# A change to a kernel

A Trainium2 kernel in raw Bass. Each change is traced through the code before it is run; then its result is given, and at the end why.

## The inputs

From the reference program:

~~~python
D_MODEL = 1024
BATCH = 1
SEQ = 256
DEPTH = 2
DEC_BATCH = 8
DEC_SEQ = 4
PAST_LEN = 2048
PAGE_SIZE = 128
CHUNK = 128
A_GROUPS = 8
A_GROUP_DIM = 128
D_A = A_GROUPS * A_GROUP_DIM
D_B = D_MODEL
CONV_W = 31
N_MEM = 256
M_HEADS = 4
M_HEAD_DIM = 256
D_M = M_HEADS * M_HEAD_DIM
PEER_HEADS = 8
PEER_KEY_DIM = 128
PEER_HALF = PEER_KEY_DIM // 2
N_KEYS = 128
N_EXPERTS = N_KEYS * N_KEYS
PEER_TOPK = 16
PEER_BLOCK = 256
EPS = 1e-6
SPLITS = [D_A, 2 * D_A, 2 * D_A + D_B, 2 * D_A + 2 * D_B, 2 * D_A + 2 * D_B + D_M,
          2 * D_A + 2 * D_B + D_M + D_MODEL, 2 * D_A + 2 * D_B + D_M + 2 * D_MODEL]
D_IN = 2 * D_A + 2 * D_B + D_M + 3 * D_MODEL
kernel_name = 'hybrid_sgu_conformer_peer_decoder_step'
_drawn_inputs = setup_inputs
def setup_inputs(seed: int = 0) -> dict:
    key = jax.random.key(seed)
    ks = iter(jax.random.split(key, 40))
    f32 = jnp.float32
    def nrm(shape, scale):
        return jax.random.normal(next(ks), shape, f32) * scale
    def gain(shape):
        return 1.0 + 0.05 * jax.random.normal(next(ks), shape, f32)
    return {
        'x_prompt': nrm((BATCH, SEQ, D_MODEL), 1.0),
        'x_sample': nrm((DEC_BATCH, DEC_SEQ, D_MODEL), 1.0),
        'mem_prompt': nrm((BATCH, N_MEM, D_MODEL), 1.0),
        'cache_mem_k': nrm((DEPTH, DEC_BATCH, N_MEM, M_HEADS, M_HEAD_DIM), 1.0),
        'cache_mem_v': nrm((DEPTH, DEC_BATCH, N_MEM, M_HEADS, M_HEAD_DIM), 1.0),
        'state_conv': nrm((DEPTH, DEC_BATCH, CONV_W - 1, D_B), 0.5),
        'norm_mix_g': gain((DEPTH, D_MODEL)),
        'w_in': nrm((DEPTH, D_MODEL, D_IN), D_MODEL ** -0.5),
        'a_ln_g': gain((DEPTH, D_A)),
        'a_ln_b': nrm((DEPTH, D_A), 0.02),
        'a_ws': nrm((DEPTH, A_GROUPS, CHUNK, CHUNK), 0.5 * CHUNK ** -0.5),
        'a_bs': gain((DEPTH, A_GROUPS, CHUNK)),
        'b_conv_w': nrm((DEPTH, CONV_W, D_B), CONV_W ** -0.5),
        'b_conv_b': nrm((DEPTH, D_B), 0.02),
        'b_ln_g': gain((DEPTH, D_B)),
        'b_ln_b': nrm((DEPTH, D_B), 0.02),
        'mem_norm_g': gain((DEPTH, D_MODEL)),
        'w_mem_k': nrm((DEPTH, D_MODEL, D_M), D_MODEL ** -0.5),
        'w_mem_v': nrm((DEPTH, D_MODEL, D_M), D_MODEL ** -0.5),
        'w_o_a': nrm((DEPTH, D_A, D_MODEL), D_A ** -0.5),
        'w_o_b': nrm((DEPTH, D_B, D_MODEL), D_B ** -0.5),
        'w_o_m': nrm((DEPTH, D_M, D_MODEL), D_M ** -0.5),
        'w_out': nrm((DEPTH, D_MODEL, D_MODEL), 0.5 * D_MODEL ** -0.5),
        'norm_ffn_g': gain((DEPTH, D_MODEL)),
        'peer_wq': nrm((DEPTH, D_MODEL, PEER_HEADS * PEER_KEY_DIM), D_MODEL ** -0.5),
        'peer_keys': nrm((DEPTH, PEER_HEADS, 2, N_KEYS, PEER_HALF), PEER_HALF ** -0.5),
        'peer_u': nrm((DEPTH, N_EXPERTS, D_MODEL), D_MODEL ** -0.5),
        'peer_v': nrm((DEPTH, N_EXPERTS, D_MODEL), (PEER_HEADS * PEER_TOPK) ** -0.5),
        'final_norm_g': gain((D_MODEL,)),
    }
def setup_inputs(seed=0):
    import zlib
    import numpy as np
    out = dict(_drawn_inputs(seed))
    spreads = {}
    factors = {'a_ln_b': 2.787,
     'a_bs': 4.172,
     'b_conv_b': 4.812,
     'b_ln_g': 3.731,
     'b_ln_b': 8.0,
     'norm_ffn_g': 3.812}
    for name, (base, spread) in spreads.items():
        noise = np.random.default_rng([zlib.crc32(name.encode()), seed]).standard_normal(out[name].shape)
        drawn = base * np.exp(spread * noise) if base else spread * noise
        out[name] = __import__('jax').numpy.asarray(drawn.astype(out[name].dtype))
    for name, factor in factors.items():
        out[name] = (out[name] * factor).astype(out[name].dtype)
    return out
~~~

## The kernel

This version passes the check below. Parts that the changes do not touch are left out, as marked.

~~~python
from contextlib import ExitStack
import numpy as np
import concourse.bass as bass
from concourse import mybir
F32 = mybir.dt.float32
U32 = mybir.dt.uint32
ALU = mybir.AluOpType
ACT = mybir.ActivationFunctionType
AX = mybir.AxisListType
P = 128
DEPTH = 2
D = 1024
KB = D // P
T_S = 32
NSEQ, DSEQ = 8, 4
# ... lines 16 to 21 left out
PH, NK, TOPK = 8, 128, 16
# ... lines 23 to 25 left out
COLS = (P, P + T_S)
TB = ((0,), (1, 2))
GROUPS = (4, 5)
STEPS = (8, 10)
# ... lines 30 to 33 left out
SCORE_SLOTS = 10
# ... lines 35 to 39 left out
def items(m):
    if m % 2 == 0:
        kinds = [("glu", 0, 8), ("mk", 0, 1), ("q", 0, 1), ("mk", 1, 2), ("q", 1, 2), ("mk", 2, 3), ("q", 2, 3), ("mk", 3, 4),
# ... lines 43 to 49 stand in the diff
RING = 4
WKIND = [("glu", 8), ("mk", 4), ("mv", 4), ("q", 4), ("va", 4), ("ua", 4), ("mg", 24), ("out", 4), ("wq", 4)]
# ... lines 52 to 56 left out
PER = dict(
    sq=(1, 2), ms=(1, 2), rt=(1, 2), xrow=(1, 2), pe_xt=(2, 3), xnt=(2, 3), head=(1, 1),
    pe_glu=(16, 16), tanh=(8, 8), sig=(8, 8), glu=(8, 8),
    memsq=(1, 0), pe_memsq=(1, 0), memvar=(1, 0), rt_mem=(1, 0), memn=(8, 0), pe_mk=(4, 0), kt=(4, 0), pe_mv=(4, 0), vm=(4, 0),
# ... lines 61 to 81 stand in the diff
    h, across = (3.6, 4.4)[p], (3.5, 4.8)[p]
    kv = 6.9
    def some(name, cost, *numbers):
        return [(f"{name}{i}", cost) for i in numbers]
# ... lines 86 to 92 left out
    if p == 0:
# ... lines 94 to 96 left out
        out += some("va", across, 2, 3) + some("mg", h, 0, 1)
    else:
        out += some("q", h, 0) + S(0) + some("q", h, 1) + S(1) + some("q", h, 2, 3) + T(0) + S(2) + some("va", across, 0)
        out += O(0) + T(1) + S(3) + some("va", across, 1) + O(1) + T(2) + some("va", across, 2) + O(2) + T(3)
# ... lines 101 to 110 stand in the diff
    _at, _place = 0.0, {}
    for _name, _cost in parts(_p):
# ... lines 113 to 122 left out
def emptied(m, name):
    last = TURN[m % 2][name][1]
    kind, i = last.rstrip("0123456789"), int(last[len(last.rstrip("0123456789")):])
    of, k = {"glu": ("glu", i + 1), "mk": ("kt", i + 1), "mv": ("vm", i + 1), "q": ("q", i + 1), "va": ("va", i + 1),
             "ua": ("ua", i + 1), "sg": ("ya", i + 1), "mg": ("mg", i + 1), "out": ("xo", i + 1), "O": ("o", i + 1)}[kind]
# ... lines 128 to 131 left out
def stepper(work):
    head = [next(work, None)]
    def upto(limit):
# ... lines 135 to 141 stand in the diff
            return ctx.enter_context(nc.sbuf_tensor(name, shape, dt))
        def sem(name):
            return ctx.enter_context(nc.semaphore(name))
        S = {name: sem("s_" + name) for name in tuple(PER) + RUN}
# ... lines 146 to 152 stand in the diff
        conv_stored, vn_stored, y_stored = sem("conv_stored"), sem("vn_stored"), sem("y_stored")
        sq_y, ms_y, rt_y = sem("sq_y"), sem("ms_y"), sem("rt_y")
        uv_region = sb("uv", [P, 2 * SLOTS * 2 * D])
# ... lines 156 to 159 left out
        consts = sb("consts", [P, 2 * P + 32 + 16])
        ident, ones = consts[:, 0:P], consts[:, P:2 * P]
        fold = consts[:, 2 * P:2 * P + 32]
        iota16 = consts[:, 2 * P + 32:2 * P + 48]
# ... lines 164 to 170 stand in the diff
        merged_flat = merged[:, :, :].rearrange("p c t -> p (c t)")
        prob = [merged_flat[:, M * i:M * (i + 1)] for i in range(2)]
# ... lines 173 to 184 left out
        sg = sb("sg", [P, 2, COLS[1]])
        rb = sb("rb", [P, COLS[1]])
        taps_s = merged_flat[:, 0:T_S * CONV_W].rearrange("p (n t w) -> p n t w", n=NSEQ, t=DSEQ)
        phase = sb("phase", [P, 4 * D])
        xr = [phase[:, 0:D], phase[0:T_S, D:2 * D]]
# ... lines 190 to 196 stand in the diff
        pqT = phase[:, 0:KB * COLS[1]].rearrange("p (c t) -> p c t", c=KB)
        xnf_s = phase[0:T_S, KB * COLS[1]:KB * COLS[1] + D]
        fing = phase[:, 0:D]
        xnf_p = sb("xnf", [P, D])
        xnf = [xnf_p[:, :], xnf_s]
        xrep = [sb(f"xrep{i}", [P, D]) for i in range(2)]
        scores = sb("scores", [P, SCORE_SLOTS, 256])
# ... lines 204 to 216 left out
        ssq, msq, rt, rstd = (stat[:, 3 * i:3 * i + 3] for i in range(4))
        rsum, rmax, nmax, rinv = (stat[:, 12 + 2 * i:14 + 2 * i] for i in range(4))
        mv = stat[:, 20:26].rearrange("p (t c) -> p t c", t=3)
        bnst = stat[:, 26:38]
        lnv, lrt, lrs = (stat[:, 38 + 2 * i:40 + 2 * i] for i in range(3))
        idx_u = sb("idx_u", [P, 112], U32)
        ids = idx_u[:, 0:32]
        top_i = idx_u[:, 32:64]
        cand_i = idx_u[:, 64:80]
        ab_u = idx_u[:, 80:112]
        bank = [ctx.enter_context(nc.psum_tensor(f"bank{i}", [P, 512], F32)) for i in range(8)]
        vbank, turn, s_bank, t_bank = bank[0:2], bank[2:5], bank[5:7], bank[7]
        block = ctx.enter_context(nc.Block())
        ROWS = (P, T_S)
        def landed(m, kind, i):
            n = ITEM[m, kind, i]
            return w_landed[n % RING], 16 * (n // RING + 1)
# ... lines 234 to 237 left out
        def buf(m, kind, i):
            return ring[ITEM[m, kind, i] % RING]
        @block.sync
        def _(sp):
            def load(m, kind, i):
                n = ITEM[m, kind, i]
                l = m // 2
                if n >= RING:
# ... lines 246 to 255 stand in the diff
                else:
                    r = NW * l + WROW[kind, i]
                    sp.dma_start(to, w_in[P * r:P * (r + 1), :]).then_inc(w_landed[n % RING], 16)
            sp.dma_start(x[:, 0], x_in[:, 0]).then_inc(x_landed[0], 16)
            sp.dma_start(consts[:, :], consts_in).then_inc(consts_landed, 16)
            for m in range(PORTIONS):
                l, p = m // 2, m % 2
                rows_l = slice(P * l, P * (l + 1))
                if p == 0:
# ... lines 265 to 272 stand in the diff
                            sp.wait_ge(S["pe_so"], at("pe_so", m, 0))
                        sp.dma_start(ext_s_flat[:, 0:KB * M], mem_in).then_inc(mem_landed, 16)
                        if m == 0:
                            sp.dma_start(x[:, 1], x_in[:, 1]).then_inc(x_landed[1], 16)
                            sp.dma_start(x[0:T_S, 2], x_in[0:T_S, 2]).then_inc(x_landed[2], 16)
                    if p == 1 and n == 0:
                        sp.wait_ge(S["pe_mv"], at("pe_mv", m, 0))
                        sp.dma_start(ext_s_flat, state_in[rows_l, :]).then_inc(state_landed, 16)
                    if p == 1 and n == 4:
# ... lines 282 to 284 left out
                        sp.dma_start(phase[:, 0:2 * D], memk_out[rows_l, :]).then_inc(k_landed, 16)
                        sp.dma_start(phase[:, 2 * D:4 * D], memv_out[rows_l, :]).then_inc(v_landed, 16)
                    load(*it)
                    kind, i = it[1:]
                    if p == 1 and (kind, i) == ("q", 3):
# ... lines 290 to 292 left out
                        sp.dma_start(convs_out[rows_l, :], ext_s_flat).then_inc(conv_stored, 16)
                    if p == 0 and (kind, i) == ("mv", 2):
                        sp.wait_ge(S["kt"], at("kt", m, 4))
                        sp.dma_start(memk_out[rows_l, :], phase[:, 0:2 * D]).then_inc(k_stored, 16)
                    if p == 0 and (kind, i) == ("va", 3):
                        sp.wait_ge(S["vm"], at("vm", m, 4))
                        sp.dma_start(memv_out[rows_l, :], phase[:, 2 * D:4 * D]).then_inc(v_stored, 16)
# ... lines 300 to 312 stand in the diff
            sp.dma_start(y_out[:, 0:D], y_rows_buf[0]).then_inc(y_stored, 16)
            sp.wait_ge(y_rows, 2)
            sp.dma_start(y_out[0:T_S, 2 * D:3 * D], y_rows_buf[2]).then_inc(y_stored, 16)
# ... lines 316 to 320 left out
            sp.wait_ge(vn_stored, DEPTH * 16)
            sp.wait_ge(y_stored, 16 * TILES)
        @block.gpsimd
        def _(pool):
# ... lines 325 to 335 left out
            def mixing(m):
# ... lines 337 to 348 left out
                if p:
# ... lines 350 to 352 left out
                    nc.gpsimd.memset(ext_s_flat[:, 0:256 * NSEQ], 0.0).then_inc(S["seq_zero"], 1)
# ... lines 354 to 369 stand in the diff
                if p:
                    nc.gpsimd.affine_select(out=wsS, in_=wsS, compare_op=ALU.is_ge, fill=0.0, base=0,
                                            pattern=[[0, KB], [1, T_S]], channel_multiplier=-1).then_inc(S["ws_masked"], 1)
# ... lines 373 to 384 left out
        def _(act):
            def A(out, in_, func, name, bias=0.0, scale=1.0, accum=None):
                ins = nc.scalar.activation(out, in_, func, bias=bias, scale=scale, **({} if accum is None else {"accum_out": accum}))
                return ins.then_inc(S[name], 1)
            def mixing(m):
# ... lines 390 to 423 left out
                def mv(i):
# ... lines 425 to 431 left out
                def weigh(h):
                    act.wait_ge(S["nm"], at("nm", m, h + 1))
                    if h >= 2:
                        act.wait_ge(S["pe_pt"], at("pe_pt", m, h - 1))
                    A(prob[h % 2], s_bank[h % 2][:, 0:M], ACT.Exp, "pexp", bias=nmax[:, h % 2:h % 2 + 1], scale=HD ** -0.5,
                      accum=rsum[:, h % 2:h % 2 + 1])
# ... lines 438 to 447 left out
                def va(i):
                    act.wait_ge(S["pe_va"], at("pe_va", m, i + 1))
# ... lines 450 to 459 left out
                    ins.then_inc(S["va"], 1)
# ... lines 461 to 505 left out
                else:
# ... lines 507 to 510 left out
                    weigh(1)
                    yield from q(3)
                    yield from turned(0)
                    yield from mixed(0)
                    yield from turned(1)
                    yield place["S3"]
                    va(0)
                    weigh(2)
                    yield place["va1"]
                    va(1)
                    yield from mixed(1)
                    yield from turned(2)
                    weigh(3)
# ... lines 524 to 535 left out
                act.wait_ge(S["lnv"], at("lnv", m, 1))
# ... lines 537 to 539 left out
                if p:
                    yield place["sv7"]
                    act.wait_ge(S["pe_so"], at("pe_so", m, NSEQ))
# ... lines 543 to 547 left out
                def gates(first, last):
                    for c in range(first, last):
                        yield place[f"mg{c + 1 if c % 8 == 0 else c}"]
                        act.wait_ge(S["pe_proj"], at("pe_proj", m, c + 1))
                        if c >= 2:
                            act.wait_ge(S["mg"], at("mg", m, c - 1))
                        A(sg[:, c % 2, 0:nt], dense(m, f"mg{c}")[:, 0:nt], ACT.Tanh, "gsig", scale=0.5)
                yield from gates(0, 8)
                for i in range(4):
                    yield place[f"ua{i}"]
                    act.wait_ge(S["pe_ua"], at("pe_ua", m, i + 1))
# ... lines 559 to 562 left out
                if p:
                    act.wait_ge(vn_stored, 16 * (l + 1))
# ... lines 565 to 579 left out
                for i, t in enumerate(tiles):
                    r = ROWS[i]
                    act.wait_ge(S["ms_f"], at("ms_f", m, i + 1))
                    A(rt[0:r, t:t + 1], msq[0:r, t:t + 1], ACT.Sqrt, "rt_f")
                yield place["tr2"]
                for i in range(2):
                    act.wait_ge(S["pe_xt2"], at("pe_xt2", m, i + 1))
                    A(xnT[:, 4 * i:4 * i + 4, 0:P], turn[i][:, :].rearrange("p (k t) -> p k t", k=4), ACT.Copy, "xnt2")
                if p:
                    act.wait_ge(S["pe_xt2"], at("pe_xt2", m, 3))
                    A(xnT[:, :, P:P + T_S], turn[2][:, 0:256].rearrange("p (k t) -> p k t", k=8), ACT.Copy, "xnt2")
                def score(k):
                    yield place[f"sc{k}"]
                    n = FIRST[m] + k
                    act.wait_ge(S["pe_sc"], at("pe_sc", m, k + 1))
                    if n >= SCORE_SLOTS:
                        act.wait_ge(S["cmax"], n - SCORE_SLOTS + 1)
                    A(scores[:, n % SCORE_SLOTS], s_bank[k % 2][:, 0:256], ACT.Copy, "score")
                for i in range(4):
                    yield place[f"wq{i}"]
                    act.wait_ge(S["pe_wq"], at("pe_wq", m, i + 1))
                    A(pqT[:, 2 * i:2 * i + 2, 0:nt], two(turn[i % 3], nt), ACT.Copy, "pq")
                    if i == 1:
                        yield from score(0)
                for k in range(1, STEPS[p]):
                    yield from score(k)
            def repeat_rows(gg, i):
                m, t, _, r0 = GROUP[gg]
                if i == 0:
                    act.wait_ge(S["xfrow"], at("xfrow", m + 1, 0))
# ... lines 610 to 635 left out
            act.wait_ge(consts_landed, 16)
# ... lines 637 to 661 left out
        def _(dve):
            V = nc.vector
            def mixing(m):
# ... lines 665 to 709 left out
                for c in range(KB):
# ... lines 711 to 731 left out
                    if p == 0 and c == 4:
# ... lines 733 to 735 left out
                        for k in range(KB):
                            V.scalar_tensor_tensor(out=memT[:, k], in0=memT[:, k], scalar=g_mem[:, k:k + 1], in1=rb_mem,
                                                   op0=ALU.mult, op1=ALU.mult).then_inc(S["memn"], 1)
                def att_max(h):
                    j = h % 2
                    yield place[f"S{h}"]
                    dve.wait_ge(S["pe_s"], at("pe_s", m, h + 1))
                    V.tensor_reduce(rmax[:, j:j + 1], s_bank[j][:, 0:M], AX.X, ALU.max)
                    dve.drain()
                    V.tensor_scalar(nmax[:, j:j + 1], rmax[:, j:j + 1], -HD ** -0.5, None, ALU.mult).then_inc(S["nm"], 1)
                def att_norm(h):
# ... lines 747 to 749 left out
                    dve.drain()
                    V.tensor_scalar(prob[j], prob[j], rinv[:, j:j + 1], None, ALU.mult).then_inc(S["p"], 1)
# ... lines 752 to 754 left out
                def max_sample(j):
                    dve.wait_ge(S["pe_sk"], at("pe_sk", m, 4 * j + 4))
                    V.tensor_reduce(rmax[:, j:j + 1], s_bank[j][:, 0:M], AX.X, ALU.max)
                    dve.drain()
                    V.tensor_scalar(nmax[:, j:j + 1], rmax[:, j:j + 1], -HD ** -0.5, None, ALU.mult).then_inc(S["nm_s"], 1)
                def norm_sample(j):
                    dve.wait_ge(S["pexp_s"], at("pexp_s", m, j + 1))
                    V.reciprocal(rinv[:, j:j + 1], rsum[:, j:j + 1])
                    dve.drain()
                    V.tensor_scalar(prob[j], prob[j], rinv[:, j:j + 1], None, ALU.mult).then_inc(S["p_s"], 1)
# ... lines 765 to 789 left out
                else:
                    dve.drain()
                    ys = yB[:, :, P:nt]
                    V.tensor_tensor(ys, ys, conv_b.unsqueeze(2).to_broadcast([P, KB, T_S]), ALU.add).then_inc(S["conv_s"], 1)
# ... lines 794 to 799 left out
                    yield from beside("q3", 2)
                    att_norm(1)
                    yield from att_max(2)
                    yield from beside("va0", 2)
                    yield from beside("T1", 1)
                    att_norm(2)
                    yield from att_max(3)
                    yield from beside("va1", 2)
                    yield from beside("T2", 1)
                    yield from beside("va2", 2)
                    att_norm(3)
                    for n in range(5):
# ... lines 812 to 820 left out
                for t in range(1 + p):
                    r = ROWS[t]
                    dve.wait_ge(S["va"], at("va", m, 4))
                    for i in range(2):
                        V.bn_stats(bnst[0:r, 6 * i:6 * i + 6], vn[t][:, 512 * i:512 * (i + 1)])
                    dve.drain()
                    V.bn_aggr(mv[0:r, t], bnst[0:r, :])
                    dve.drain()
# ... lines 829 to 831 left out
                ins.then_inc(S["lnv"], 1)
                if p:
                    yield from beside("sv0", 1)
# ... lines 835 to 846 stand in the diff
                    for c in range(first, last):
                        yield place[f"mg{c + 1 if c % 8 == 0 else c}"]
                        dve.wait_ge(S["pe_proj"], at("pe_proj", m, c + 1))
                        dve.wait_ge(S["gsig"], at("gsig", m, c + 1))
                        gate_c, out = sg[:, c % 2, 0:nt], merged[:, c % KB, 0:nt]
                        own = dense(m, f"mg{c}")[:, 256:256 + nt]
                        if c < KB:
                            V.scalar_tensor_tensor(out=out, in0=gate_c, scalar=1.0, in1=own, op0=ALU.add, op1=ALU.mult).then_inc(S["mg"], 1)
                        else:
                            V.scalar_tensor_tensor(out=gate_c, in0=gate_c, scalar=1.0, in1=own, op0=ALU.add, op1=ALU.mult)
# ... lines 857 to 863 stand in the diff
                    if i == 1:
                        yield from beside("ua3", 2)
                    yield place[f"sg{i}"]
                    conv(2)
                    dve.wait_ge(S["pe_sgu"], at("pe_sgu", m, i + 1))
                    dve.wait_ge(S["ua"], at("ua", m, i + 1))
                    u = yMA[:, 2 * i:2 * i + 2, 0:nt]
                    V.tensor_tensor(u, u, two(dense(m, f"sg{i}"), nt), ALU.mult).then_inc(S["ya"], 1)
# ... lines 872 to 875 left out
                V.scalar_tensor_tensor(out=yB[:, :, 0:nt], in0=s_bank[0][:, 0:nt].unsqueeze(1).to_broadcast([P, KB, nt]), scalar=-1.0 / D,
                                       in1=yB[:, :, 0:nt], op0=ALU.mult, op1=ALU.add).then_inc(S["cd"], 1)
# ... lines 878 to 880 left out
                V.tensor_scalar(rb[:, 0:nt], t_bank[:, 0:nt], 1.0 / D, EPS, ALU.mult, ALU.add).then_inc(S["cvar"], 1)
                dve.wait_ge(S["rt_c"], at("rt_c", m, 1))
                V.reciprocal(rb[:, 0:nt], rb[:, 0:nt])
                dve.drain()
                V.tensor_tensor(yB[:, :, 0:nt], yB[:, :, 0:nt], rb[:, 0:nt].unsqueeze(1).to_broadcast([P, KB, nt]), ALU.mult).then_inc(S["cn"], 1)
                yield from gated(13, 24, 0)
                for i in range(4):
                    yield place[f"out{i}"]
                    dve.wait_ge(S["pe_out"], at("pe_out", m, i + 1))
                    xs, got = x[:, p, 256 * i:256 * (i + 1)], dense(m, f"out{i}")
                    ins = V.scalar_tensor_tensor(out=xs, in0=got[:, 0:256], scalar=0.5, in1=xs, op0=ALU.mult, op1=ALU.add)
                    if p:
                        for g in range(4):
                            xs = x[0:T_S, 2, 256 * i + 64 * g:256 * i + 64 * (g + 1)]
                            ins = V.scalar_tensor_tensor(out=xs, in0=got[32 * g:32 * (g + 1), 256:320], scalar=0.5, in1=xs,
                                                         op0=ALU.mult, op1=ALU.add)
                    ins.then_inc(S["xo"], 1)
                for i, t in enumerate(tiles):
# ... lines 899 to 912 stand in the diff
                dve.drain()
                V.max_index(idx[:, 0:8], vals[:, 0:8], src)
                V.match_replace(scratch, vals[:, 0:8], src, NEG)
                dve.drain()
                V.max(vals[:, 8:16], scratch)
                dve.drain()
                V.max_index(idx[:, 8:16], vals[:, 8:16], scratch)
            def pick_half(s, half):
                if half == 0:
                    m = next(i for i in range(PORTIONS) if s < FIRST[i + 1])
                    dve.wait_ge(S["score"], at("score", m, s - FIRST[m] + 1))
                    dve.drain()
                top16(top_v[:, 16 * half:16 * half + 16], top_i[:, 16 * half:16 * half + 16],
                      scores[:, s % SCORE_SLOTS, NK * half:NK * (half + 1)], rest[:, NK * half:NK * (half + 1)])
            def pick_pairs():
                dve.drain()
# ... lines 929 to 931 left out
                dve.drain()
                top16(cand_v, cand_i, cand, rest)
                dve.drain()
                V.tensor_scalar(ncmax, cand_v[:, 0:1], -1.0, None, ALU.mult).then_inc(S["cmax"], 1)
            def pick_experts(s, l):
                V.tensor_scalar(ab_u[:, 0:16], cand_i, 4, None, ALU.logical_shift_right)
                V.tensor_scalar(ab_u[:, 16:32], cand_i, 15, None, ALU.bitwise_and)
                dve.drain()
                V.tensor_copy(ab_f, ab_u)
                dve.drain()
# ... lines 942 to 944 left out
                dve.drain()
                for half in range(2):
                    part = oh3[:, 16 * half:16 * half + 16]
                    V.tensor_tensor(part, part, top_if[:, 16 * half:16 * half + 16].unsqueeze(1).to_broadcast([P, 16, 16]), ALU.mult)
                dve.drain()
                V.tensor_reduce(pick_k, oh3, AX.X, ALU.add)
                dve.drain()
                V.scalar_tensor_tensor(out=eid_f, in0=pick_k[:, 0:16], scalar=float(NK), in1=pick_k[:, 16:32], op0=ALU.mult, op1=ALU.add)
                dve.drain()
                V.tensor_scalar(ids[:, 16 * (s % 2):16 * (s % 2) + 16], eid_f, float(NEXP * l), None, ALU.add).then_inc(S["ids"], 1)
            def gates(s):
                dve.wait_ge(S["gexp"], s + 1)
                V.reciprocal(grec, gsum)
                dve.drain()
                V.tensor_scalar(gate[:, 16 * (s % 2):16 * (s % 2) + 16], gexp, grec, None, ALU.mult)
                dve.drain()
# ... lines 961 to 1043 left out
        def _(pe):
            MM = nc.tensor.matmul
# ... lines 1046 to 1073 left out
            def mixing(m):
# ... lines 1075 to 1107 left out
                def mv(i):
# ... lines 1109 to 1153 left out
                def va(i):
# ... lines 1155 to 1254 left out
                def project(c, branch):
                    down(dense(m, f"mg{c}")[:, 256:256 + nt], weights(m, "mg", c), 1, lambda k: branch[:, k, 0:nt]).then_inc(S["pe_proj"], 1)
                def gated(first, last, branch):
                    for c in range(first, last):
                        yield place[f"mg{c}"]
                        gate(c)
                        project(c, branch)
# ... lines 1262 to 1272 left out
                pe.wait_ge(S["o"], at("o", m, 4))
                if p:
# ... lines 1275 to 1281 stand in the diff
                    for b in range(2):
                        ins = down(out[:, 256 * b:256 * b + nt], w, b, tokens)
                    ins.then_inc(S["pe_ua"], 1)
                def spatial(i):
                    yield place[f"sg{i}"]
                    if i == 0:
                        pe.wait_ge(S["ln_done"], at("ln_done", m, 1 + p))
                        pe.wait_ge(S["ws_masked"], at("ws_masked", m, 1 + p))
                    out = bank_for(f"sg{i}")
# ... lines 1291 to 1303 stand in the diff
                yield from ua(2)
                yield from spatial(0)
                yield from ua(3)
# ... lines 1307 to 1336 left out
                for i in range(4):
                    yield place[f"out{i}"]
                    w, out = weights(m, "out", i), bank_for(f"out{i}")
                    if i == 0:
                        pe.wait_ge(S["mg"], at("mg", m, 24))
                    ins = across(out[:, 0:256], lambda k: merged[:, k, 0:P], w)
# ... lines 1343 to 1348 stand in the diff
                def score(k):
                    yield place[f"sc{k}"]
                    if k == 0:
                        pe.wait_ge(*landed(m, "keys", 0))
# ... lines 1353 to 1363 stand in the diff
                    if i == 0:
                        pe.wait_ge(S["xnt2"], at("xnt2", m, 2 + p))
# ... lines 1366 to 1370 left out
                    ins.then_inc(S["pe_wq"], 1)
# ... lines 1372 to 1389 left out
            pe.wait_ge(consts_landed, 16)
# ... lines 1391 to 1397 left out
def kernel(**inputs):
    import concourse.bacc as bacc
    from concourse.bass_utils import run_bass_kernel_spmd
    I = {k: np.asarray(v) for k, v in inputs.items()}
    L = DEPTH
# ... lines 1403 to 1414 left out
    for l in range(L):
        w = cols(I["w_in"][l])
        part = [w[:, :, D * i:D * (i + 1)] for i in range(8)]
# ... lines 1418 to 1421 left out
        tiles = blocks(part[3], part[2])
# ... lines 1423 to 1426 left out
        wl.append(np.stack(tiles))
    wall = np.stack(wl)
    def chan(a):
# ... lines 1430 to 1452 stand in the diff
    outs = {
        "y_out": (P, 3 * D), "memk_out": (L * P, 2 * D), "memv_out": (L * P, 2 * D), "convp_out": (L * P, KB * PAST),
        "convs_out": (L * P, KB * NSEQ * (PAST + DSEQ)), "vn_out": (L * T_S, D),
# ... lines 1456 to 1468 left out
    vn = r["vn_out"].reshape(L, NSEQ, DSEQ, D)
    return tuple(np.ascontiguousarray(a) for a in (y_prompt, y_sample, mk, mvv, cp, cs, vn))
~~~

## The check

Each version is built for the chip and then run in the instruction-level simulator with its race detector on. The run must end, and the outputs must be finite and agree with the reference within bounds. A version can fail by a data race, a semaphore race, a deadlock, NaN or inf, wrong values, a read of memory that it has not written, or a refusal by the build. The simulator fills memory that was never written with NaN and refuses most reads of bytes that still belong to an earlier tile.

## Change 1, to the kernel above

~~~diff
--- before.py
+++ after.py
@@ -43,7 +43,7 @@
                  ("mv", 0, 1), ("q", 3, 4), ("mv", 1, 4), ("va", 0, 4)]
     else:
         kinds = [("glu", 0, 8), ("q", 0, 4), ("va", 0, 3), ("ck", 0, 8), ("va", 3, 4), ("cv", 0, 8)]
-    kinds += [("mg", 0, 8), ("ua", 0, 4), ("mg", 8, 24), ("out", 0, 4), ("ffn", 0, 1), ("wq", 0, 2), ("keys", 0, 1), ("wq", 2, 4)]
+    kinds += [("mg", 0, 8), ("ua", 0, 4), ("mg", 8, 24), ("out", 0, 4), ("wq", 0, 2), ("keys", 0, 1), ("wq", 2, 4)]
     return [(m, k, i) for k, a, b in kinds for i in range(a, b)]
 ITEMS = [it for m in range(PORTIONS) for it in items(m)]
 ITEM = {it: n for n, it in enumerate(ITEMS)}
@@ -61,21 +61,20 @@
     pe_q=(4, 4), q=(4, 4), pe_s=(4, 4), nm=(4, 4), pexp=(4, 4), p=(4, 4), pe_pt=(4, 4), pt=(4, 4), pe_o=(4, 4), o=(4, 4),
     conv_s=(0, 1), seq_zero=(0, 1), qz=(0, 1), pe_sk=(0, 8), nm_s=(0, 2), pexp_s=(0, 2), p_s=(0, 2), pe_pts=(0, 2),
     pz=(0, 2), pe_so=(0, 8), osel=(0, 1), pe_ot=(0, 1), o_s=(0, 1),
-    pe_va=(4, 4), va=(4, 4), lnv=(1, 1), rt_ln=(1, 2), ln_norm=(1, 2), ln_g=(1, 2), ln_done=(1, 2),
+    pe_va=(4, 4), va=(4, 4), lnv=(1, 1), rt_ln=(1, 2), pe_lng=(1, 1), ln_g=(1, 2), pe_lnb=(1, 1), ln_done=(1, 2),
     pe_ua=(4, 4), ua=(4, 4), ws_masked=(1, 2), pe_sgu=(4, 4), ya=(4, 4),
     conv=(1, 1), pe_csum=(1, 1), cd=(1, 1), csq=(1, 1), pe_csq=(1, 1), cvar=(1, 1), rt_c=(1, 1), cn=(1, 1), yb=(8, 8),
     pe_proj=(24, 24), gsig=(24, 24), mg=(24, 24), pe_out=(4, 4), xo=(4, 4),
-    sq_f=(1, 2), ms_f=(1, 2), rt_f=(1, 2), xfrow=(1, 2), pe_xt2=(2, 3), xnt2=(2, 3),
+    pe_ffn=(1, 1), sq_f=(1, 2), ms_f=(1, 2), rt_f=(1, 2), xfrow=(1, 2), pe_xt2=(2, 3), xnt2=(2, 3),
     pe_wq=(4, 4), pq=(4, 4), pe_sc=STEPS, score=STEPS,
 )
 RUN = ("ids", "cmax", "gexp", "scaled", "dots", "gel", "diag", "v_used", "xrep", "xadd")
 def at(name, m, k):
     return sum(PER[name][i % 2] for i in range(m)) + k
 def freed(m, kind, i):
-    nt = len(TB[m % 2])
     name, k = {"glu": ("pe_glu", 2 * i + 2), "mk": ("pe_mk", i + 1), "mv": ("pe_mv", i + 1), "q": ("pe_q", i + 1),
                "ck": ("pe_sk", i + 1), "va": ("pe_va", i + 1), "cv": ("pe_so", i + 1), "mg": ("pe_proj", i + 1),
-               "ua": ("pe_ua", i + 1), "out": ("pe_out", i + 1), "ffn": ("xfrow", nt), "wq": ("pe_wq", i + 1),
+               "ua": ("pe_ua", i + 1), "out": ("pe_out", i + 1), "wq": ("pe_wq", i + 1),
                "keys": ("pe_sc", STEPS[m % 2])}[kind]
     return name, at(name, m, k)
 def parts(p):
@@ -101,10 +100,10 @@
         out += some("sk", 2.5, 0, 1, 2) + O(3) + some("sk", 2.5, 3, 4, 5, 6, 7) + some("pts", 0.8, 0) + some("va", across, 3)
         out += some("sv", 2.5, 0, 1) + some("pts", 0.8, 1) + some("sv", 2.5, 2, 3, 4, 5, 6, 7)
         out += some("mg", h / 2, 0) + [("ot", 0.8)] + some("mg", 3 * h / 2, 1)
-    out += some("mg", h, *range(2, 8)) + some("ua", h, 0, 1, 2) + some("sg", 2.5, 0)
+    out += some("mg", h, 2) + [("lng", 1.8)] + some("mg", h, 3, 4) + [("lnb", 1.8)] + some("mg", h, 5, 6, 7) + some("ua", h, 0, 1, 2) + some("sg", 2.5, 0)
     out += some("ua", h, 3) + some("sg", 2.5, 1, 2, 3) + some("mg", h, 8, 9) + [("csum", 3)] + some("mg", h, 10, 11, 12) + [("csq", 3)]
     out += some("mg", h, *range(13, 24)) + some("out", across, *range(4))
-    out += [("tr2", 12)] + some("wq", h, 0, 1) + some("sc", 1, 0) + some("wq", h, 2, 3) + some("sc", 1, *range(1, STEPS[p]))
+    out += [("ffn", 1.8), ("tr2", 11)] + some("wq", h, 0, 1) + some("sc", 1, 0) + some("wq", h, 2, 3) + some("sc", 1, *range(1, STEPS[p]))
     return out
 PLACE = []
 for _p in range(2):
@@ -135,7 +134,7 @@
         while head[0] is not None and head[0] <= limit:
             head[0] = next(work, None)
     return upto
-def build(nc, x_in, consts_in, mem_in, cache_in, state_in, w_in, small_in, rows_in, ffn_in, fing_in, ws_in, wss_in, bs_in,
+def build(nc, x_in, consts_in, mem_in, cache_in, state_in, w_in, small_in, vecs_in, fing_in, ws_in, wss_in,
           keys_in, uv_in, y_out, memk_out, memv_out, convp_out, convs_out, vn_out):
     with ExitStack() as ctx:
         def sb(name, shape, dt=F32):
@@ -146,7 +145,7 @@
         w_landed = [sem(f"w_landed{i}") for i in range(RING)]
         uv_landed = [sem(f"uv_landed{i}") for i in range(SLOTS)]
         x_landed = [sem(f"x_landed{t}") for t in range(TILES)]
-        consts_landed, small_landed, rows_landed = sem("consts_landed"), sem("small_landed"), sem("rows_landed")
+        consts_landed, small_landed = sem("consts_landed"), sem("small_landed")
         mem_landed, state_landed, ws_landed = sem("mem_landed"), sem("state_landed"), sem("ws_landed")
         k_stored, v_stored, k_landed, v_landed = sem("k_stored"), sem("v_stored"), sem("k_landed"), sem("v_landed")
         fing_landed, y_rows = sem("fing_landed"), sem("y_rows")
@@ -164,7 +163,8 @@
         small = sb("small", [P, KB * CONV_W + 5 * KB])
         wconv = small[:, 0:KB * CONV_W].rearrange("p (c w) -> p c w", c=KB)
         g_mix, g_mem, conv_b, bln_g, bln_b = (small[:, KB * (CONV_W + i):KB * (CONV_W + i + 1)] for i in range(5))
-        bs8 = sb("bs8", [KB, P])
+        vecs = sb("vecs", [P, P])
+        BS, LN_G, LN_B, FFN_G = (slice(32 * i, 32 * i + KB) for i in range(4))
         def feature(name):
             return sb(name, [P, KB, COLS[1]])
         xnT, yMA, yB, merged = feature("xnT"), feature("yMA"), feature("yB"), feature("merged")
@@ -190,7 +190,6 @@
         kT = phase[:, 0:2 * D].rearrange("p (c t) -> p c t", c=KB)
         vmem = phase[:, 2 * D:4 * D].rearrange("p (m d) -> p m d", m=2)
         vn = [phase[:, 0:D], phase[0:T_S, D:2 * D]]
-        a_ln_g, a_ln_b = phase[:, 2 * D:3 * D], phase[:, 3 * D:4 * D]
         wsT = phase[:, 2 * D:3 * D].rearrange("p (g t) -> p g t", g=KB)
         wsS = phase[0:T_S, 3 * D:3 * D + KB * T_S].rearrange("p (g t) -> p g t", g=KB)
         csq = phase[:, 0:KB * COLS[1]].rearrange("p (c t) -> p c t", c=KB)
@@ -246,10 +245,8 @@
                     name, k = freed(*ITEMS[n - RING])
                     sp.wait_ge(S[name], k)
                 to = ring[n % RING]
-                if kind == "ffn":
-                    sp.dma_start(to[:, 0:D], ffn_in[P * l:P * (l + 1), :]).then_inc(w_landed[n % RING], 16)
-                elif kind == "keys":
-                    sp.dma_start(to, keys_in[P * l:P * (l + 1), :]).then_inc(w_landed[n % RING], 16)
+                if kind == "keys":
+                    sp.dma_start(to[:, 0:D], keys_in[P * l:P * (l + 1), :]).then_inc(w_landed[n % RING], 16)
                 elif kind in ("ck", "cv"):
                     r = 2 * NSEQ * l + (NSEQ if kind == "cv" else 0) + i
                     sp.dma_start(to, cache_in[P * r:P * (r + 1), :]).then_inc(w_landed[n % RING], 16)
@@ -265,8 +262,9 @@
                     if m:
                         sp.wait_ge(S["yb"], at("yb", m, 0))
                         sp.wait_ge(S["pe_sgu"], at("pe_sgu", m, 0))
+                        sp.wait_ge(S["pe_ffn"], at("pe_ffn", m, 0))
                     sp.dma_start(small[:, :], small_in[rows_l, :]).then_inc(small_landed, 16)
-                    sp.dma_start(bs8[:, :], bs_in[KB * l:KB * (l + 1), :]).then_inc(small_landed, 16)
+                    sp.dma_start(vecs[:, :], vecs_in[rows_l, :]).then_inc(small_landed, 16)
                 for n, it in enumerate(items(m)):
                     if p == 0 and n == 4:
                         if m:
@@ -300,13 +298,12 @@
                     if (kind, i) == (("mg", 2), ("ck", 5))[p]:
                         sp.wait_ge(S["pe_o"], at("pe_o", m, 4))
                         sp.wait_ge(v_stored, 16 * (l + 1))
-                        sp.dma_start(phase[:, 2 * D:4 * D], rows_in[rows_l, :]).then_inc(rows_landed, 16)
-                    if (kind, i) == ("ua", 1):
-                        sp.wait_ge(S["ln_done"], at("ln_done", m, 1 + p))
                         sp.dma_start(wsT, ws_in[rows_l, :].rearrange("p (g t) -> p g t", g=KB)).then_inc(ws_landed, 16)
                         if p:
                             sp.dma_start(wsS, wss_in[T_S * l:T_S * (l + 1), :].rearrange("p (g t) -> p g t", g=KB)).then_inc(ws_landed, 16)
-                            sp.dma_start(vn_out[T_S * l:T_S * (l + 1), :], vn[1]).then_inc(vn_stored, 16)
+                    if p and (kind, i) == ("ua", 1):
+                        sp.wait_ge(S["ln_done"], at("ln_done", m, 2))
+                        sp.dma_start(vn_out[T_S * l:T_S * (l + 1), :], vn[1]).then_inc(vn_stored, 16)
             sp.wait_ge(S["pe_sc"], at("pe_sc", PORTIONS, 0))
             sp.dma_start(fing, fing_in).then_inc(fing_landed, 16)
             sp.wait_ge(y_rows, 1)
@@ -354,16 +351,7 @@
                     pool.wait_ge(S["seq_zero"], at("seq_zero", m, 1))
                     pool.wait_ge(S["q"], at("q", m, 4))
                     nc.gpsimd.tensor_copy(seqz_own, yMA[:, :, P:P + T_S].rearrange("p b (n t) -> p n b t", n=NSEQ)).then_inc(S["qz"], 1)
-                for t in range(1 + p):
-                    r = ROWS[t]
-                    yield place[f"mg{2 * t + 4 - 3 * p}"]
-                    pool.wait_ge(rows_landed, 16 * (m + 1))
-                    pool.wait_ge(S["ln_norm"], at("ln_norm", m, t + 1))
-                    nc.gpsimd.tensor_tensor(vn[t], vn[t], a_ln_g[0:r], ALU.mult).then_inc(S["ln_g"], 1)
-                    yield place[f"mg{2 * t + 5 - 3 * p}"]
-                    pool.wait_ge(S["ln_g"], at("ln_g", m, t + 1))
-                    nc.gpsimd.tensor_tensor(vn[t], vn[t], a_ln_b[0:r], ALU.add).then_inc(S["ln_done"], 1)
-                yield place["ua1"]
+                yield place["mg3"]
                 pool.wait_ge(ws_landed, 48 * l + (48 if p else 16))
                 nc.gpsimd.affine_select(out=wsT, in_=wsT, compare_op=ALU.is_ge, fill=0.0, base=0,
                                         pattern=[[0, KB], [1, P]], channel_multiplier=-1).then_inc(S["ws_masked"], 1)
@@ -835,12 +823,6 @@
                     norm_sample(1)
                 for n in range(1, 4 * p):
                     yield from beside(f"sv{n}", 2)
-                for t in range(1 + p):
-                    r = ROWS[t]
-                    dve.wait_ge(S["rt_ln"], at("rt_ln", m, t + 1))
-                    V.reciprocal(lrs[0:r, t:t + 1], lrt[0:r, t:t + 1])
-                    dve.drain()
-                    V.tensor_scalar(vn[t], vn[t], mv[0:r, t, 0:1], lrs[0:r, t:t + 1], ALU.subtract, ALU.mult).then_inc(S["ln_norm"], 1)
                 for n in range(4, 8 * p):
                     yield from beside(f"sv{n}", 1)
                 def gated(first, last, taps):
@@ -857,7 +839,31 @@
                             dve.drain()
                             V.tensor_tensor(out, out, gate_c, ALU.add).then_inc(S["mg"], 1)
                         conv(taps)
-                yield from gated(0, 8, 2)
+                def halves(row, n):
+                    return row[:, 512 * n:512 * (n + 1)]
+                yield from gated(0, 3, 2)
+                yield place["lng"]
+                for t in range(1 + p):
+                    r = ROWS[t]
+                    dve.wait_ge(S["rt_ln"], at("rt_ln", m, t + 1))
+                    V.reciprocal(lrs[0:r, t:t + 1], lrt[0:r, t:t + 1])
+                dve.wait_ge(S["pe_lng"], at("pe_lng", m, 1))
+                for t in range(1 + p):
+                    r = ROWS[t]
+                    for n in range(2):
+                        ins = V.scalar_tensor_tensor(out=halves(vn[t], n), in0=halves(vn[t], n), scalar=mv[0:r, t, 0:1],
+                                                     in1=s_bank[n][0:r, :], op0=ALU.subtract, op1=ALU.mult)
+                    ins.then_inc(S["ln_g"], 1)
+                yield from gated(3, 5, 2)
+                yield place["lnb"]
+                dve.wait_ge(S["pe_lnb"], at("pe_lnb", m, 1))
+                for t in range(1 + p):
+                    r = ROWS[t]
+                    for n in range(2):
+                        ins = V.scalar_tensor_tensor(out=halves(vn[t], n), in0=halves(vn[t], n), scalar=lrs[0:r, t:t + 1],
+                                                     in1=s_bank[n][0:r, :], op0=ALU.mult, op1=ALU.add)
+                    ins.then_inc(S["ln_done"], 1)
+                yield from gated(5, 8, 2)
                 for i in range(3):
                     yield from beside(f"ua{i}", 2)
                 for i in range(4):
@@ -899,14 +905,16 @@
                     r = ROWS[i]
                     dve.wait_ge(S["sq_f"], at("sq_f", m, i + 1))
                     V.tensor_scalar(msq[0:r, t:t + 1], ssq[0:r, t:t + 1], 1.0 / D, EPS, ALU.mult, ALU.add).then_inc(S["ms_f"], 1)
-                dve.wait_ge(*landed(m, "ffn", 0))
+                dve.wait_ge(S["pe_ffn"], at("pe_ffn", m, 1))
                 for i, t in enumerate(tiles):
                     r = ROWS[i]
                     dve.wait_ge(S["rt_f"], at("rt_f", m, i + 1))
                     V.reciprocal(rstd[0:r, t:t + 1], rt[0:r, t:t + 1])
                     dve.drain()
-                    V.scalar_tensor_tensor(out=xnf[i], in0=x[0:r, t], scalar=rstd[0:r, t:t + 1], in1=buf(m, "ffn", 0)[0:r, 0:D],
-                                           op0=ALU.mult, op1=ALU.mult).then_inc(S["xfrow"], 1)
+                    for n in range(2):
+                        ins = V.scalar_tensor_tensor(out=halves(xnf[i], n), in0=halves(x[0:r, t], n), scalar=rstd[0:r, t:t + 1],
+                                                     in1=s_bank[n][0:r, :], op0=ALU.mult, op1=ALU.mult)
+                    ins.then_inc(S["xfrow"], 1)
                 yield place["end"]
             def top16(vals, idx, src, scratch):
                 V.max(vals[:, 0:8], src)
@@ -1275,7 +1283,22 @@
                     pe.wait_ge(S["o_s"], at("o_s", m, 1))
                 project(0, yMA)
                 project(1, yMA)
-                yield from gated(2, 8, yMA)
+                def spread(rows, name):
+                    for n in range(2):
+                        for g in range(4):
+                            k = rows.start + 4 * n + g
+                            ins = MM(s_bank[n][:, P * g:P * (g + 1)], ident[rows, k:k + 1].to_broadcast([KB, P]), vecs[rows, :],
+                                     start=True, stop=True)
+                    ins.then_inc(S[name], 1)
+                yield from gated(2, 3, yMA)
+                yield place["lng"]
+                pe.wait_ge(small_landed, 32 * (l + 1))
+                spread(LN_G, "pe_lng")
+                yield from gated(3, 5, yMA)
+                yield place["lnb"]
+                pe.wait_ge(S["ln_g"], at("ln_g", m, 1 + p))
+                spread(LN_B, "pe_lnb")
+                yield from gated(5, 8, yMA)
                 def ua(i):
                     yield place[f"ua{i}"]
                     w, out = weights(m, "ua", i), bank_for(f"ua{i}")
@@ -1291,13 +1314,13 @@
                     for b in range(2):
                         g, a = 2 * i + b, 256 * b
                         ch = slice(P * g, P * (g + 1))
-                        row_g = ident[0:KB, g:g + 1].to_broadcast([KB, P])
+                        row_g = ident[BS, g:g + 1].to_broadcast([KB, P])
                         MM(out[:, a:a + P], vn[0][:, ch], wsT[:, g], start=True, stop=False)
-                        ins = MM(out[:, a:a + P], row_g, bs8[:, :], start=False, stop=True)
+                        ins = MM(out[:, a:a + P], row_g, vecs[BS, :], start=False, stop=True)
                         if p:
                             MM(out[:, a + P:a + nt], vn[1][:, ch], wsS[:, g], start=True, stop=False)
                             ins = MM(out[:, a + P:a + nt].rearrange("p (n t) -> p n t", n=NSEQ), row_g,
-                                     bs8[:, 0:DSEQ].unsqueeze(1).to_broadcast([KB, NSEQ, DSEQ]), start=False, stop=True)
+                                     vecs[BS, 0:DSEQ].unsqueeze(1).to_broadcast([KB, NSEQ, DSEQ]), start=False, stop=True)
                     ins.then_inc(S["pe_sgu"], 1)
                 yield from ua(0)
                 yield from ua(1)
@@ -1343,6 +1366,8 @@
                     if p:
                         ins = across_sample(out, lambda k: merged[:, k, P:nt], w)
                     ins.then_inc(S["pe_out"], 1)
+                yield place["ffn"]
+                spread(FFN_G, "pe_ffn")
                 yield place["tr2"]
                 pe.wait_ge(S["xo"], at("xo", m, 4))
                 transposes(xnf[0], xnf[1], "pe_xt2", m, "xfrow")
@@ -1353,11 +1378,14 @@
                     pe.wait_ge(S["pq"], at("pq", m, 2 if k == 0 else 4))
                     if k >= 2:
                         pe.wait_ge(S["score"], at("score", m, k - 1))
-                    keys = buf(m, "keys", 0).rearrange("p (h n) -> p h n", h=PH)
+                    keys = buf(m, "keys", 0)[:, 0:D].rearrange("p (h n) -> p h n", h=PH)
                     a = GROUP[(FIRST[m] + k) // 2][2]
                     for i in range(4):
                         h = 4 * (k % 2) + i
-                        ins = MM(s_bank[k % 2][32 * i:32 * (i + 1), 0:256], pqT[:, h, a:a + 32], keys[:, h], start=True, stop=True)
+                        for b in range(2):
+                            part = slice(64 * b, 64 * (b + 1))
+                            ins = MM(s_bank[k % 2][32 * i:32 * (i + 1), NK * b:NK * (b + 1)], pqT[part, h, a:a + 32], keys[part, h],
+                                     start=True, stop=True)
                     ins.then_inc(S["pe_sc"], 1)
                 for i in range(4):
                     yield place[f"wq{i}"]
@@ -1430,23 +1458,19 @@
         return a.reshape(L, KB, P).transpose(0, 2, 1)
     wc = I["b_conv_w"].reshape(L, CONV_W, KB, P).transpose(0, 3, 2, 1).reshape(L, P, -1)
     small = np.concatenate([wc] + [chan(I[n]) for n in ("norm_mix_g", "mem_norm_g", "b_conv_b", "b_ln_g", "b_ln_b")], axis=2)
-    rows = np.concatenate([I["a_ln_g"], I["a_ln_b"]], axis=1)
-    rows = np.broadcast_to(rows[:, None], (L, P, 2 * D))
-    ffn = np.broadcast_to(I["norm_ffn_g"][:, None], (L, P, D))
+    vecs = np.stack([I["a_bs"], *(I[n].reshape(L, KB, P) for n in ("a_ln_g", "a_ln_b", "norm_ffn_g"))], axis=1)
+    vecs = np.concatenate([vecs, np.zeros((L, 4, 32 - KB, P), vecs.dtype)], axis=2)
     fing = np.broadcast_to(I["final_norm_g"][None], (P, D))
     ws = I["a_ws"].transpose(0, 3, 1, 2)
     wss = np.zeros((L, NSEQ, DSEQ, KB, NSEQ, DSEQ), ws.dtype)
     for n in range(NSEQ):
         wss[:, n, :, :, n, :] = ws[:, :DSEQ, :, :DSEQ]
-    kt = I["peer_keys"].transpose(0, 2, 4, 1, 3)
-    keys = np.zeros((L, 2, 64, PH, 2, NK), kt.dtype)
-    for half in range(2):
-        keys[:, half, :, :, half, :] = kt[:, half]
+    keys = I["peer_keys"].transpose(0, 2, 4, 1, 3)
     arrays = {
         "x_in": x_rows.reshape(P, TILES, D), "consts_in": consts, "mem_in": memT, "cache_in": cache.reshape(-1, 2 * D),
         "state_in": state.reshape(L * P, -1), "w_in": wall.reshape(L * NW * P, -1), "small_in": small.reshape(L * P, -1),
-        "rows_in": rows.reshape(L * P, -1), "ffn_in": ffn.reshape(L * P, -1), "fing_in": fing, "ws_in": ws.reshape(L * P, -1),
-        "wss_in": wss.reshape(L * T_S, -1), "bs_in": I["a_bs"].reshape(L * KB, P), "keys_in": keys.reshape(L * P, -1),
+        "vecs_in": vecs.reshape(L * P, P), "fing_in": fing, "ws_in": ws.reshape(L * P, -1),
+        "wss_in": wss.reshape(L * T_S, -1), "keys_in": keys.reshape(L * P, -1),
         "uv_in": np.concatenate([I["peer_u"], I["peer_v"]], axis=2).reshape(-1, 2 * D),
     }
     arrays = {k: np.ascontiguousarray(a) for k, a in arrays.items()}
~~~

### Trace

1. Hunks in order.
- `items`: the "ffn" ring item goes, so later ITEM numbers fall by one per portion.
- `PER`/`freed`: `ln_norm` goes; `pe_lng`, `pe_lnb`, `pe_ffn` come at one per portion.
- `parts`: places "lng" after mg2, "lnb" after mg4, "ffn" before tr2.
- `build` and sems: `vecs_in` replaces three inputs; `rows_landed` goes.
- Allocation: `vecs` [128,128] replaces `bs8` [8,128]; `a_ln_g`/`a_ln_b` views of `phase` go.
- SP: keys fill half a slot; `vecs` load gains a guard; wsT/wsS load moves from ua1 to mg2/ck5.
- Pool: both layernorm `tensor_tensor` ops go; the mask moves to mg3.
- DVE: layernorm becomes two PSUM-fed stages; the ffn gain reads `s_bank`.
- PE: `spread` into s_bank[0:2]; bias rows from `vecs`; scores split into two K=64 matmuls.
- Host: `vecs` and dense `keys`.

2. Does the ring stay consistent? `ITEM` is built from `items`, and `landed`, `buf` and `load` all use n % 4. Loading keys waits for item n-4: in out0..3, wq0, wq1, keys that is out2, freed by `pe_out`. PE reaches score(0) after wq1, so keys can arrive. The printed ffn load, read and `freed` entry all go. Closed.

3. Who writes `vecs`? Per layer, SP loads `small` and `vecs`, each +16 on `small_landed`. PE waits 32*(l+1): 32, then 64. The layer 1 reload waits `pe_sgu` and `pe_ffn` at at(m,0)=2 for m=2. FFN_G is the last read of the layer, after both LN spreads, so the overwrite is ordered. SP waiting there cannot starve PE, because every item of portion 1 is already issued. SBUF per partition is unchanged: 512 bytes for each tensor.

4. Values of `spread`. Host rows are [L,4,32,128]; for i=1..3 and k below 8, row 32i+k holds channels 128k..128k+127. For LN_G, rows.start=32; n=0,g=0 uses k=32, and ident[32:40,32:33] is one only in its first row. n=1,g=3 uses k=39, writes columns 384:512 of s_bank[1], and carries channels 896:1024. FFN_G starts at partition 96, an aligned row-tile start. Each matmul is a complete group. By the Trainium skill's PSUM page, `first_mm` clears written bits over the bank but not data, so four start=True writes to disjoint columns keep their values.

5. Is `s_bank` free at lng? PE has waited `o` at 4, and with p=1 also `o_s`, before project(0). The attention reads precede these. LN_B waits `ln_g` at 1+p, incremented by the last DVE read of LN_G. Spatial waits `ln_done` before later use. By ffn, s_bank[0] was read by `cd` before the normalised branch's projections. After FFN_G, score(0) follows transposes that take "xfrow" as their wait name, and the `pq` wait. The interior of `transposes` is left out; its call names the wait. Printed order closes these bank uses.

6. Layernorm arithmetic: stage one is (vn-mean)*g, stage two is that times lrs plus b, which is the correct affine result. Could `lrs` or `vn` be read stale on DVE, as the skill warns for undrained neighbours? Between them stands `dve.wait_ge(S["pe_lnb"], ...)`; PE increments it after waiting `ln_g`, which comes from DVE after both reciprocals and all halves. VectorE is a strict FIFO, so this is a real semaphore path. `mv` was drained after bn_aggr, and `lrt` is covered by `rt_ln`. In the ffn stage `rstd` has a drain. Each stt has one PSUM tensor input, 512 fp32 wide, and equal start partitions. Legal.

7. LN cycle? PE order: mg2, lng, mg3, mg4, lnb, mg5. DVE order is the same. DVE at lng needs PE's spread, which needs only `small_landed`. PE at lnb needs `ln_g`, already behind DVE's mg2. The new waits form no cycle.

8. Early wsT load. wsT is phase 2048:3072, wsS is phase[0:32,3072:3328]. Both lie inside 2048:4096, the former gain load's target, under the same `pe_o` and `v_stored` waits. vn occupies 0:2048, so no overlap. Pool waits 16 in m=0, 48 in m=1, 64 in m=2, 96 in m=3, matching increments of 16 and 32. SP's load needs PE only to finish attention, before mg3. The vn store waits `ln_done` for both tiles at ua1; weights for mg5 are loaded by then, so SP blocks nothing DVE needs. Removing Pool's work removes its waits too.

9. The ffn place. PE does `yield place["ffn"]`, while DVE waits `pe_ffn` without yielding it; its previous place is out3. Could PE first run expert work, up to ffn, that needs DVE expert work due after out3? The window is one out item: 3.5 or 4.8 units. The expert generators and their places are left out, so no such dependence is shown. This remains a possible deadlock, not an established one.

10. Score values. Host keys become [half*64+d, h*128+n]. `keys[part,h]` is [64,128], and output columns 128b:128b+128 match the old block-diagonal result. pqT[part] starts at 0 or 64, equal to the keys' start. Shapes and values agree for k=0, a middle k and the last.

11. Are the halves ordered at the bank? b=0 uses row tile 0 and b=1 row tile 64, both into the same bank and quadrant 32i, with no wait between. The Trainium skill's PSUM page says different row tiles may not access one bank at once, and measures a collision for such writes at four or more fp32 columns. Here each has 128. Columns are disjoint, which does not help on silicon. Does the instruction-level check see it? The matmuls come from one engine, and the skill also says MATMULs start and complete in program order; byte ranges are disjoint. A detector ordering by engine accepts this; one modelling row tiles reports a bank conflict. This is the serious open risk.

12. Host argument order: vecs, fing, ws, wss, keys, uv matches the new signature. `halves` is defined before both DVE uses; `xfrow` still counts one per tile.

13. Weighing: values, semaphores, legality and space close on printed lines. The first-ranked risk is the row-tile pair in score; second is DVE's unyielded ffn wait. For a pass, the riskiest added PSUM reuse is LN_B over LN_G, closed by `pe.wait_ge(S["ln_g"], at("ln_g", m, 1 + p))`. The forecast is a pass in the simulator, with a bank conflict as the main alternative.

Verdict before the run: it passes the check (chance of passing: 68 in 100).

### Result

The version failed with a data race.

~~~text
PsumBankConflict: PSUM bank conflict (core 0): PE WRITE(bank5) and the earlier PE WRITE(bank5) both use PSUM bank 5, partitions 0-31, and nothing orders them: the earlier instruction is PE instruction #977 and engine PE is only synchronized with PE instructions through #976. PSUM collision: two Tensor Engine matmuls from different row tiles (stationary operands at SBUF partitions 0 and 64, tiling mode 64x32) write the same PSUM bank quadrant (partitions 0-31 and 0-31) without ordering. The PE array runs different row tiles of one tiling mode concurrently; on trn2 this is NRT error 1004 (PSUM_COLLISION) at 4 or more fp32 columns per matmul and silently wrong sums at 1-2 columns.
Prior Instruction I-12830 :  PE Matmult wait:S[s_pq]>=2 out=[dt.float32@bank5_set:[[512, 32], [1, 128]]] in=[dt.float32@ring_set+4096:[[8192, 64], [1, 128]], dt.float32@phase_set:[[4096, 64], [1, 32]]] start_tensor_calc=True stop_tensor_calc=True tile_size=(64, 32) tile_position=(0, 0) 
Current Instruction I-12831 :  PE Matmult out=[dt.float32@bank5_set+128:[[512, 32], [1, 128]]] in=[dt.float32@ring_set+528384:[[8192, 64], [1, 128]], dt.float32@phase_set+262144:[[4096, 64], [1, 32]]] start_tensor_calc=True stop_tensor_calc=True tile_size=(64, 32) tile_position=(64, 0) 
~~~

## Trying a fix

Step 11 found this fault. I-12830 and I-12831 are its `b=0` and `b=1` matmuls at `k=0`, `i=0`: `tile_position` (0, 0) and (64, 0), `bank5`, partitions 0-31. PE is synchronized only through #976, so #977 needs a completion wait before the second half.

~~~diff
--- before.py
+++ after.py
@@ -67,5 +67,5 @@
     pe_proj=(24, 24), gsig=(24, 24), mg=(24, 24), pe_out=(4, 4), xo=(4, 4),
     pe_ffn=(1, 1), sq_f=(1, 2), ms_f=(1, 2), rt_f=(1, 2), xfrow=(1, 2), pe_xt2=(2, 3), xnt2=(2, 3),
-    pe_wq=(4, 4), pq=(4, 4), pe_sc=STEPS, score=STEPS,
+    pe_wq=(4, 4), pq=(4, 4), sc_half=STEPS, pe_sc=STEPS, score=STEPS,
 )
 RUN = ("ids", "cmax", "gexp", "scaled", "dots", "gel", "diag", "v_used", "xrep", "xadd")
@@ -1381,10 +1381,13 @@
                     keys = buf(m, "keys", 0)[:, 0:D].rearrange("p (h n) -> p h n", h=PH)
                     a = GROUP[(FIRST[m] + k) // 2][2]
-                    for i in range(4):
-                        h = 4 * (k % 2) + i
-                        for b in range(2):
-                            part = slice(64 * b, 64 * (b + 1))
+                    for b in range(2):
+                        part = slice(64 * b, 64 * (b + 1))
+                        for i in range(4):
+                            h = 4 * (k % 2) + i
                             ins = MM(s_bank[k % 2][32 * i:32 * (i + 1), NK * b:NK * (b + 1)], pqT[part, h, a:a + 32], keys[part, h],
                                      start=True, stop=True)
+                        if b == 0:
+                            ins.then_inc(S["sc_half"], 1)
+                            pe.wait_ge(S["sc_half"], at("sc_half", m, k + 1))
                     ins.then_inc(S["pe_sc"], 1)
                 for i in range(4):
~~~

The four `b=0` matmuls use separate quadrants; `sc_half` rises when the last completes, and PE waits for it before any `b=1` write. One increment per step matches `at("sc_half", m, k + 1)`, so PE cannot wait on a later instruction of its own. The cost is one semaphore and a PE wait in each score step. The `spread` row tiles are already separated by waits such as `ln_g`. DVE's wait on `pe_ffn` beside expert work in the second portion remains the main hidden risk. Chance of passing: 80 in 100.

The patched version deadlocked.

~~~text
DeadlockException: Deadlock detected!
simulate(): machine quiescent with 23 timeline(s) still parked — deadlock:
  Core 0: ACT waits for DVE, DVE waits for ACT.
  Core 0: ACT is stuck at I-3387 (Activation, kernel.py:375): s_dots (Sem186) is 14 and must be >= 15. DVE I-19464 (ISA, kernel.py:978) would add 1, but comes 6 instructions after I-7132, where DVE is stuck; 273 more instructions would add to it.
  Core 0: DVE is stuck at I-7132 (Reciprocal, kernel.py:737): s_pexp (Sem124) is 6 and must be >= 7. ACT I-3402 (Activation, kernel.py:375) would add 1, but comes 12 instructions after I-3387, where ACT is stuck; 9 more instructions would add to it.
  Core 0: SP is stuck at I-231 (DMACopy, kernel.py:252): s_pe_va (Sem143) is 6 and must be >= 7. PE I-13441 (Matmult, kernel.py:1068) would add 1, but comes 52 instructions after I-13386, where PE is stuck; 9 more instructions would add to it.
~~~

### A second try, on top of the first

The first race is gone; a deadlock it hid shows. DVE is at `s_pexp` 6, waiting for 7, which in portion 1 is head 2: `att_norm(2)`. Its last place was `T1`. ACT yields `S3` before `weigh(2)`, so it first runs expert work up to `S3` and there needs `s_dots` 15. DVE would supply that at the `S3` yield opening `att_max(3)`, 6 instructions after `att_norm(2)`. The cycle was latent; the new costs in `parts` likely moved a group's dots between `T1` and `S3`. SP waits behind PE's `pe_va`. DVE must reach `S3` before waiting for what ACT gives after it; a yield there leaves the places alone. Step 9 named the same slip at `ffn`: DVE waits `pe_ffn` from place `out3`, so a yield goes there too.

~~~diff
--- before.py
+++ after.py
@@ -791,4 +791,5 @@
                     yield from beside("va0", 2)
                     yield from beside("T1", 1)
+                    yield place["S3"]
                     att_norm(2)
                     yield from att_max(3)
@@ -906,4 +907,5 @@
                     dve.wait_ge(S["sq_f"], at("sq_f", m, i + 1))
                     V.tensor_scalar(msq[0:r, t:t + 1], ssq[0:r, t:t + 1], 1.0 / D, EPS, ALU.mult, ALU.add).then_inc(S["ms_f"], 1)
+                yield place["ffn"]
                 dve.wait_ge(S["pe_ffn"], at("pe_ffn", m, 1))
                 for i, t in enumerate(tiles):
~~~

At `S3`, DVE and ACT now run expert work to the same limit, and neither needs `pexp` 7 for it; `nm` for head 2 is already signalled. The second `S3` yield then finds nothing left. At `ffn`, DVE now yields at the same place as PE, and `ms_f` is signalled before the yield, so ACT can proceed. No count or space changes. The risk is another latent cycle under the shifted places, in left-out code of portion 2 or the sample attention. Chance of passing: 66 in 100.

The patched version passed the check.

The pass confirms that the race and the `s_pexp` cycle are gone; the patched version was not run on a chip. The `sc_half` wait cures the collision with real order, and gives up the overlap of the two row tiles within a score step; the compact keys stay. The `ffn` yield was not tested alone, so its need is unproven. That `T1` was DVE's last place rests on left-out `beside`. That the work on `s_dots` 15 falls due at `S3`, and that the new costs moved it there, rests on left-out code too. The message counts its 6 instructions from the `Reciprocal` inside `att_norm(2)`, not from the end of `att_norm(2)`.

## Why change 1 failed

The deciding rule, from the PSUM skill page, is that different row tiles may not access one bank at the same time and software must order them. The page's measured collision, like the message, is for one 32-partition quadrant of a bank. The fault is real on a chip too: error 1004 at four or more fp32 columns per matmul, and each half here writes 128. Before the change, one K=128 matmul over zero-padded keys wrote all 256 columns, so there was no pair of row tiles.

The second fault has its own rule: before an engine waits for something that another engine gives only after a place, it must itself have done the expert work that the other engine needs to get past that place.

The trace in hindsight. Step 11 found the exact pair and then let it go: "The matmuls come from one engine, and the skill also says MATMULs start and complete in program order". Ordered starts and ends do not prevent overlap: starts for different row tiles can be about 4 ns apart, while 128 columns stream for about 53 ns even warm. The stated check runs a race detector, so the step should have ended in a forecast of failure. Step 13's claim that legality closes on printed lines falls with it.

Step 1 noted the new places in `parts`, and step 7 looked only at the new waits. No step asked whether the shifted costs put expert work between existing yields, as the second try infers for `T1` and `S3`. Step 13's claim that semaphores close falls there.

Step 3 also errs: `at(m,0)` is 2 for `pe_ffn` at m=2, but `pe_sgu=(4, 4)` makes that wait 8. The ordering conclusion stands.

Step 9's possible deadlock was never shown by a run. The patched version yields `ffn` on DVE before the wait, so its pass does not decide that question.

To carry over. Disjoint columns and one issuing engine do not protect them. When a change shifts the places of a schedule, recheck the old waits between the yields too.
